# A change to a kernel

A Trainium2 kernel in raw Bass. Each change is traced through the code before it is run; then its result is given, and at the end why.

## The inputs

From the reference program:

~~~python
D_MODEL = 1024
BATCH = 1
SEQ = 256
DEPTH = 1
CHUNK = 64
Q_BLOCK = 128
SB_HEADS = 8
SB_HEAD_DIM = D_MODEL // SB_HEADS
SB_WIDTH = SB_HEADS * SB_HEAD_DIM
RET_HEADS = 4
RET_KEY_DIM = D_MODEL // RET_HEADS
RET_VAL_DIM = D_MODEL // RET_HEADS
RET_QK_WIDTH = RET_HEADS * RET_KEY_DIM
RET_WIDTH = RET_HEADS * RET_VAL_DIM
ROPE_BASE = 10000.0
EPS = 1e-6
SPLIT_SIZES = (SB_WIDTH, SB_WIDTH, SB_WIDTH, SB_WIDTH,
               RET_QK_WIDTH, RET_QK_WIDTH, RET_WIDTH, RET_WIDTH,
               D_MODEL, D_MODEL)
IN_COLS = sum(SPLIT_SIZES)
SPLIT_POINTS = tuple(int(v) for v in np.cumsum(SPLIT_SIZES)[:-1])
MLA_HEADS = 8
QK_NOPE = 64
QK_ROPE = 32
QK_HEAD = QK_NOPE + QK_ROPE
V_HEAD = 64
Q_LORA = 256
KV_LORA = 128
ROPE_THETA = 10000.0
RWKV_HEADS = 8
RWKV_HEAD = 64
RWKV_DIM = RWKV_HEADS * RWKV_HEAD
DECAY_LORA = 64
AAA_LORA = 64
GATE_LORA = 128
GN_EPS = 64e-5
PEER_HEADS = 8
N_KEYS = 128
N_EXPERTS = N_KEYS * N_KEYS
D_KEY = 256
HALF_KEY = D_KEY // 2
TOPK = 16
def setup_inputs(seed=0):
    out = dict(first_inputs(seed))
    for name, value in second_inputs(seed + 1).items():
        if name != "x":
            out[name + "_2"] = value
    return out
def setup_inputs(seed=0):
    import zlib
    import numpy as np
    out = dict(_drawn_inputs(seed))
    spreads = {}
    factors = {'b_merge': 8.0,
     'sb_q_gain': 8.0,
     'sb_k_gain': 8.0,
     'ret_out_gain': 3.529,
     'norm_mix_2': 5.083,
     'q_a_norm_2': 64.0,
     'w_uq_2': 17.644,
     'kv_a_norm_2': 64.0,
     'q_norm_2': 64.0,
     'k_norm_2': 64.0,
     'w_decay_up_2': 64.0,
     'w_aaa_up_2': 3.545,
     'aaa_base_2': 5.002,
     'k_k_2': 64.0,
     'k_a_2': 7.525,
     'r_k_2': 4.091,
     'ln_x_w_2': 64.0,
     'ln_x_b_2': 200.0,
     'norm_ffn_2': 39.168,
     'w_ukv_2': 5.022,
     'w_o_mla_2': 4.987,
     'decay_base_2': 8.0,
     'w_query_2': 8.0,
     'sub_keys1_2': 8.0,
     'sub_keys2_2': 8.0,
     'expert_down_2': 8.0,
     'expert_up_2': 8.0}
    for name, (base, spread) in spreads.items():
        noise = np.random.default_rng([zlib.crc32(name.encode()), seed]).standard_normal(out[name].shape)
        drawn = base * np.exp(spread * noise) if base else spread * noise
        out[name] = __import__('jax').numpy.asarray(drawn.astype(out[name].dtype))
    for name, factor in factors.items():
        out[name] = (out[name] * factor).astype(out[name].dtype)
    return out
~~~

## The kernel

This version passes the check below. Parts that the changes do not touch are left out, as marked.

~~~python
from contextlib import ExitStack
import numpy as np
import concourse.bass as bass
from concourse import mybir
from concourse.alu_op_type import AluOpType as ALU
F32 = mybir.dt.float32
I32 = mybir.dt.int32
U32 = mybir.dt.uint32
F32R = mybir.dt.float32r
ACT = mybir.ActivationFunctionType
AX = mybir.AxisListType.X
P = 128
S = 256
TT = S // P
D = 1024
KT = D // P
CW = 512
# ... lines 18 to 25 left out
N_KEYS, PEER_H, TOPK = 128, 8, 16
# ... lines 27 to 32 left out
def constants():
# ... lines 34 to 38 left out
    tok = np.arange(S, dtype=np.float32)[:, None]
# ... lines 40 to 43 left out
    full = np.arange(S)
# ... lines 45 to 64 left out
    c["iota"] = np.broadcast_to(t * 1.0, (P, P))
    inv = np.float32(10000.0) ** (-np.arange(ROPE // 2, dtype=np.float32) / np.float32(ROPE // 2))
    c["invf"] = np.broadcast_to(inv[None, :], (P, ROPE // 2))
    second = {k: np.asarray(v, np.float32) for k, v in c.items()}
    return first, second
def pack(tables):
    at, where = 0, {}
# ... lines 72 to 74 left out
    return np.ascontiguousarray(np.concatenate(list(tables.values()), 1)), where
class Banks:
    def __init__(self):
        self.used, self.at = [0] * 8, {}
    def use(self, key, b):
        assert key not in self.at, key
        self.at[key] = (b, self.used[b])
# ... lines 82 to 85 left out
        self.eng, self.sem, self.n = eng, sem, 0
    def settle(self, instruction):
        instruction.then_inc(self.sem, 1)
        self.n += 1
        self.eng.wait_ge(self.sem, self.n)
# ... lines 91 to 93 left out
def program(nc, ctx, I, out):
    pe, v, a, g, sp = nc.tensor, nc.vector, nc.scalar, nc.gpsimd, nc.sync
    def sem(name):
        return ctx.enter_context(nc.semaphore(name))
    psum = Banks()
    full = [sem(f"bank{b}_full") for b in range(8)]
    free = [sem(f"bank{b}_free") for b in range(8)]
    v_own, a_own, g_own = Own(v, sem("vector_own")), Own(a, sem("scalar_own")), Own(g, sem("pool_own"))
# ... lines 102 to 108 left out
    ada_in = [sem(f"ada{p}_in") for p in range(NP)]
# ... lines 110 to 130 left out
    y_centred, y_squared, y_summed, y_rooted, bonus_v, y_done = (
        sem("y_centred"), sem("y_squared"), sem("y_summed"), sem("y_rooted"), sem("bonus_v"), sem("y_done"))
    down_in, up_in = [sem(f"down{j}_in") for j in range(4)], [sem(f"up{j}_in") for j in range(4)]
    h_high_ready, h_low_ready = sem("h_high_ready"), sem("h_low_ready")
    down_high, down_low, up_high, up_low_dve, up_low_pool = (
# ... lines 136 to 142 stand in the diff
        n = int(np.prod(shape)) * 4
        t = nc.alloc_sbuf_tensor_at(name, [P, *shape], dt, offset=cursor[0])
        cursor[0] += (n + 31) // 32 * 32
        assert cursor[0] <= nc.sbuf_usable_end, (name, cursor[0])
        return t.ap()
    bank = [ctx.enter_context(nc.psum_tensor(f"bank{b}", [P, CW], F32)).ap() for b in range(8)]
    def fill(key, b):
        b, n = psum.use(key, b)
        if n:
            pe.wait_ge(free[b], n)
        return bank[b]
    def filled(key):
        return full[psum.at[key][0]]
    def emptied(key):
        return free[psum.at[key][0]]
    def held(eng, key):
        b, n = psum.at[key]
        eng.wait_ge(full[b], n + 1)
        return bank[b]
    def clear(eng, key):
        b, n = psum.at[key]
        eng.wait_ge(free[b], n + 1)
    side_next, block_next = [0], [0]
    def side(key):
        side_next[0] += 1
        return fill(key, 4 + (side_next[0] - 1) % 4)
    ident = carve("ident", P)
    hT_at = cursor[0]
    hT = carve("hT", KT, S)
    hT_flat = hT.rearrange("p k n -> p (k n)")
    slot_at = cursor[0]
    slot = [carve(f"slot{j}", KT * CW) for j in range(2)]
    stat = carve("stat", 192)
    col = carve("col", 3)
    cT, cs = carve("cT", KT), carve("cs", KT)
    gain1 = carve("gain1", KT)
    modT = carve("modT", 8, KT)
    lasting_top = cursor[0]
    X = carve("X", TT, D)
    gt = carve("gt", D)
    persistent_top = cursor[0]
    def table(name):
        src, where = (I["first"], I["first_at"]) if name in I["first_at"] else (I["second"], I["second_at"])
        at, n = where[name]
# ... lines 187 to 196 left out
    chunks += [(("query", c), I["w_query_2"][0], c * CW, CW) for c in range(4)]
    chunk_at = {name: i for i, (name, *_) in enumerate(chunks)}
# ... lines 199 to 205 left out
    def over_tokens(x, at, n):
        return x[:, at:at + n].unsqueeze(2).broadcast_to([P, n, P])
# ... lines 208 to 214 left out
    work_top = cursor[0]
    ada_w = [P1[:, p // 3, RQ + 2 * (p % 3):RQ + 2 * (p % 3) + 2, :].rearrange("p g d -> p (g d)")
             .rearrange("p (k n) -> p k n", k=KT) for p in range(NP)]
# ... lines 218 to 220 left out
    cursor[0] = work_top
# ... lines 222 to 232 left out
    cursor[0] = work_top
    oaT, obT = carve("oaT", KT, S), carve("obT", KT, S)
# ... lines 235 to 239 left out
    cursor[0] = persistent_top
# ... lines 241 to 249 left out
    mla_weights = cursor[0]
# ... lines 251 to 256 left out
    mu_at = cursor[0]
    mu = carve("mu", 3 * RD + 256)
    block2_top = cursor[0]
    lat = carve("lat", TT, Q_LORA + KV_LORA)
    latT = carve("latT", 3, S)
# ... lines 262 to 273 left out
    omT = hT_flat[:, 0:4 * S].rearrange("p (k n) -> p k n", k=4)
# ... lines 275 to 283 left out
    cursor[0] = block2_top
    RW = carve("RW", TT, 3 * RD + 256)
    beta, kappa = carve("beta", TT, RD), carve("kappa", TT, RD)
    arT = carve("arT", 4, 2, S)
    betaT, kappaT = carve("betaT", 4, S), carve("kappaT", 4, S)
    ldT = carve("ldT", 2, S)
    WT = carve("WT", 4, S)
    Gend = carve("Gend", 4, 4)
    temps = cursor[0]
    sg, a_, kk, kx = (carve(n, TT, RD) for n in ("sg", "a", "kk", "kx"))
    cursor[0] = mla_weights
    alpha, u0 = carve("alpha", TT, RD), carve("u0", TT, RD)
    cursor[0] = mu_at
# ... lines 297 to 305 left out
    cursor[0] = temps
    AT, BT, D1, D2, XI, YI, T1_ = (carve(n, TT, RH, RN) for n in ("AT", "BT", "D1", "D2", "XI", "YI", "T1_"))
    cursor[0] = temps
    ysq, yT, aside2 = carve("ysq", TT, RD), carve("yT", 4, S), carve("aside2", TT, D)
# ... lines 310 to 315 left out
    def both(x):
        return x.unsqueeze(1).broadcast_to([P, TT, RD])
    def by_head(x):
        return x.rearrange("p t (h d) -> p t h d", h=RH)
    def each(x):
        return x.unsqueeze(3).broadcast_to([P, TT, RH, RN])
    def mask(x, n=RH):
        return x.unsqueeze(1).broadcast_to([P, n, RN])
    def chunk(t, cp):
# ... lines 325 to 331 stand in the diff
    dT_high = [carve(f"dT_high{j}", KT, P) for j in range(2)]
    raw = [carve(f"raw{j}", KT, P) for j in range(2)]
    cursor[0] -= 2 * 4 * D
    up_hi = [carve(f"up_high{j}", D) for j in range(2)]
    hT_high = carve("hT_high", KT, S)
    gl = [carve(f"gl{j}", S) for j in range(2)]
    sel_at = cursor[0]
    A_high, A_low = ([carve(f"{n}{j}", S) for j in range(2)] for n in ("A_high", "A_low"))
    cursor[0] = sel_at
    selT = carve("selT", 3, S)
    iota = carve("iota_keys", P)
    coeff_at = max(cursor[0], sel_at + 4 * 4 * S)
    cursor[0] = hT_at
    hT_low = carve("hT_low", KT, S)
    cursor[0] = slot_at + 4 * KT * CW
# ... lines 347 to 353 stand in the diff
    keys, keysT = carve("keys", 2, P), carve("keysT", 2, P)
    qT, sc = carve("qT", 2 * PEER_H, S), carve("sc", TH, 2, N_KEYS)
    scv = sc.rearrange("p (t h) a n -> p t h a n", t=TT)
    peer_tmp = carve("peer_tmp", TT, D)
    s_now, s_rest = carve("s_now", HALVES, N_KEYS), carve("s_rest", HALVES, N_KEYS)
    best, which = carve("best", HALVES, TOPK), carve("which", HALVES, TOPK, dt=U32)
    cand, cand_rest = carve("cand", PAIRS, TOPK, TOPK), carve("cand_rest", PAIRS, TOPK * TOPK)
    best_sum, which_sum = carve("best_sum", PAIRS, TOPK), carve("which_sum", PAIRS, TOPK, dt=U32)
    top_v, top_at = carve("top_v", TH, TOPK), carve("top_at", TH, TOPK, dt=U32)
    top_key = carve("top_key", TH, 2, TOPK, dt=U32)
    gates = carve("gates", TH, TOPK)
    gate_norm = carve("gate_norm", TH)
# ... lines 366 to 373 stand in the diff
    def pe_turn(tag, tiles, size=4):
        for k in range(0, len(tiles), size):
            b = fill((tag, k // size), 4 + (k // size) % 4)
            for n in range(size):
                m = pe.transpose(b[:, n * P:(n + 1) * P], tiles[k + n], ident)
            m.then_inc(filled((tag, k // size)), 1)
    def pe_features(tag, tmp, base):
        for t in range(TT):
            pe.wait_ge(normed, base + t + 1)
            for k in range(0, KT, 4):
                b = fill((tag, t, k // 4), 4 + 2 * t + k // 4)
# ... lines 385 to 387 left out
    def pe_sums(key, lhs, w, t):
        b = block_next[0]
        block_next[0] = (b + 1) % 4
        sums = fill(key, b)[:, 0:w.shape[2]]
# ... lines 392 to 403 left out
    def pe_ada(i, q):
        for p in PIECES[q]:
            row = fill(("ada", i, p), 4 + p % 2)[0:1, 0:AW]
            pe.wait_ge(ada_summed, i * NP + p + 1)
            pe.matmul(row, lhsT=col[:, 0:1], rhs=ada_acc[p], start=True, stop=True).then_inc(filled(("ada", i, p)), 1)
    def pe_sb_turn(i, j):
        b = fill(("sbT", i, j), 4 + j)
# ... lines 411 to 415 left out
    def pe_sb_score(i, j):
        z, q, k = fill(("sbz", i, j), 6 + j), sb_T[j][:, 0, :], sb_T[j][:, 1, :]
# ... lines 418 to 421 left out
    def pe_sb_keep(i, j):
        z = fill(("sbk", i, j), 6 + j)
# ... lines 424 to 427 left out
    def pe_sb_weigh(i, j):
        o, w = fill(("sbo", i, j), 4 + j), sb_w[j]
# ... lines 430 to 434 left out
    def pe_ret_turn(i, j):
        pe.wait_ge(ret_rotated, 2 * i + j + 1)
        for qk in range(2):
            b = fill(("retT", i, j, qk), 4 + 2 * j + qk)
# ... lines 439 to 442 left out
    def pe_ret_score(i, j):
        z, q, k = fill(("retz", i, j), 4 + 2 * j), ret_T[j][:, 0], ret_T[j][:, 1]
# ... lines 445 to 449 left out
    def pe_ret_weigh(i, j):
        o, w = fill(("reto", i, j), 5 + 2 * j), ret_w[j]
# ... lines 452 to 456 left out
    def pe_first_block():
# ... lines 458 to 463 left out
        for i in range(4):
            for q in range(4):
                pe_block(("in", 2 * i + q // 2), hT, q % 2)
# ... lines 467 to 547 left out
        for half in range(2):
            for t in range(TT):
                pe_sums(("uq", half, t), latT, w_uq[:, :, half * n:(half + 1) * n], t)
        for half in range(2):
# ... lines 552 to 567 left out
    def pe_rwkv():
# ... lines 569 to 582 left out
        for t in range(TT):
            tok = slice(t * P, (t + 1) * P)
            for which in range(2):
# ... lines 586 to 588 left out
                pe.matmul(b, lhsT=ones_row[0:1, :], rhs=base_rows[0:1, which, :], start=False,
                          stop=True).then_inc(filled(("low", t, which)), 1)
# ... lines 591 to 655 left out
    def pe_states():
# ... lines 657 to 681 left out
        for c in range(4):
# ... lines 683 to 695 left out
            for h in range(RH):
                o = b[HALF[h % 2], h // 2 * RN:(h // 2 + 1) * RN]
                at = slice(h * RN, (h + 1) * RN)
# ... lines 699 to 703 left out
        for t in range(TT):
            b = side(("yd", t))
            for h in range(RH):
                for rows in HALF:
                    at = slice(h * RN, (h + 1) * RN)
# ... lines 709 to 719 left out
    def pe_mix():
# ... lines 721 to 736 left out
        for c in range(2):
            for t in range(TT):
                pe_block(("out2", c), hT, t)
    def pe_query():
        b = fill(("keysT",), 4)
# ... lines 742 to 748 left out
        for c in range(4):
            name = ("query", c)
            w = chunk_view(name)
            pe.wait_ge(chunk_in[chunk_at[name] % 2], 16 * (chunk_at[name] // 2 + 1))
            for t in range(2):
                b = block_next[0]
                block_next[0] = (b + 1) % 4
                sums = fill((*name, 0, t), b).rearrange("p (a n) -> p a n", a=2)
                for k2 in range(2):
                    for k in range(KT):
                        m = pe.matmul(sums[:, k2, :], lhsT=w[:, k, (2 * t + k2) * P:(2 * t + k2 + 1) * P], rhs=hT[:, k, :],
                                      start=(k == 0), stop=(k == KT - 1))
# ... lines 761 to 764 left out
            for t in range(TT):
                b = side(("score", c, t))
                o = b.rearrange("p (h a n) -> p h a n", h=2, a=2)
                for h in range(2):
                    for k2 in range(2):
                        m = pe.matmul(o[:, h, k2, :], lhsT=qT[:, 4 * c + 2 * h + k2, t * P:(t + 1) * P],
                                      rhs=keysT[:, k2, :], start=True, stop=True)
                m.then_inc(filled(("score", c, t)), 1)
    def pe_three(o, lhs, lhs_high, rhs, rhs_high, start, stop):
        pe.matmul(o, lhsT=lhs_high.bitcast(F32R), rhs=rhs_high.bitcast(F32R), start=start, stop=False,
                  skip_group_check=True)
        pe.matmul(o, lhsT=lhs_high.bitcast(F32R), rhs=rhs.bitcast(F32R), start=False, stop=False,
                  skip_group_check=True)
        return pe.matmul(o, lhsT=lhs.bitcast(F32R), rhs=rhs_high.bitcast(F32R), start=False, stop=stop,
                         skip_group_check=True)
    def pe_tile_turn(n):
        pe.wait_ge(down_in[n % 4], 16 * (n // 4 + 1))
        for k4 in range(2):
            b = fill(("turn", n, k4), 4 + k4)
            for k in range(4):
                m = pe.transpose(b[:, k * P:(k + 1) * P], down_tile[n % 4][:, (4 * k4 + k) * P:(4 * k4 + k + 1) * P], ident)
# ... lines 786 to 792 stand in the diff
            clear(pe, ("turn", n, 1))
        for k in range(KT):
# ... lines 795 to 838 stand in the diff
    pe_rwkv()
    pe_invert()
    pe_states()
    pe_mix()
# ... lines 843 to 854 left out
    def v_features(tag, tmp, gain, bias, base):
        for t in range(TT):
# ... lines 857 to 859 left out
            for k in range(2):
                key, to = (tag, t, k), hT[:, 4 * k:4 * k + 4, t * P:(t + 1) * P]
                b = held(v, key).rearrange("p (k n) -> p k n", k=4)
                v.tensor_tensor(to, b, over_tokens(gain, 4 * k, 4), ALU.mult).then_inc(emptied(key), 1)
                if bias is not None:
                    clear(v, key)
                    v.tensor_tensor(to, to, over_tokens(bias, 4 * k, 4), ALU.add).then_inc(h_biased, 1)
# ... lines 867 to 869 left out
    def v_ada_sum(i, q):
        for p in PIECES[q]:
# ... lines 872 to 875 left out
            for k in range(1, KT):
                m = v.scalar_tensor_tensor(ada_acc[p], ada_w[p][:, k, :], cs[:, k:k + 1], ada_acc[p], ALU.mult, ALU.add)
                if k < KT - 1:
# ... lines 879 to 886 left out
    def v_sb_norm(i, j):
# ... lines 888 to 890 left out
        v.tensor_tensor(sb_n[j], P1[:, :, Q_:K_ + 1, h * SB_D:(h + 1) * SB_D],
                        sb_sums[:, :, :, h:h + 1].broadcast_to([P, TT, 2, SB_D]), ALU.mult).then_inc(sb_normed, 1)
# ... lines 893 to 897 left out
    def v_sb_score(i, j):
        z = bank[6 + j]
# ... lines 900 to 902 left out
        v.tensor_tensor(diag, diag, lt.unsqueeze(1).broadcast_to([P, 2, P]), ALU.mult).then_inc(emptied(("sbz", i, j)), 1)
# ... lines 904 to 910 left out
    def v_ret_rotate(i, j):
        if i:
            held(v, ("retT", i - 1, j, 1))
        c, s = (x.unsqueeze(2).broadcast_to([P, TT, 2, P]) for x in (cos1, sin1))
# ... lines 915 to 929 left out
    def v_first_block():
        for k, x in enumerate((1.0, EPS, GN_EPS)):
# ... lines 932 to 975 left out
        at = slice(part * CW, (part + 1) * CW)
# ... lines 977 to 1094 left out
        for t, at in enumerate((slice(0, P), slice(P, 3 * P))):
# ... lines 1096 to 1116 left out
        for half in range(2):
            v_take(("uq", half, 0), Qm[:, 0, half * n:(half + 1) * n])
        for half in range(2):
            v_take(("ukv", half, 0), KVm[:, 0, half * CW:(half + 1) * CW])
        for half in range(2):
# ... lines 1122 to 1132 left out
        for dst, src, f, x, n, at in ((qh, Qv, 0, q_gain[:, 0:NOPE], NOPE, 0), (qh, Qv, 1, q_gain[:, NOPE:], ROPE, NOPE),
                                      (kh, KVv, 2, k_gain[:, 0:NOPE], NOPE, 0)):
# ... lines 1135 to 1220 left out
    def v_states():
# ... lines 1222 to 1228 left out
        for c in range(4):
# ... lines 1230 to 1241 left out
            v.tensor_tensor(states[:, c + 1], states[:, c + 1], Gend[:, :, c:c + 1].broadcast_to([P, 4, RN]),
# ... lines 1243 to 1253 left out
    def v_mix():
# ... lines 1255 to 1274 left out
        v_turn("m2T", by_tile(hT, KT), 4)
        for c in range(2):
            at = slice(c * CW, (c + 1) * CW)
# ... lines 1278 to 1285 left out
    def v_high(dst, src):
        return v.tensor_copy(dst.bitcast(F32R), src)
    def v_low(dst, src, high):
        return v.tensor_tensor(dst.bitcast(F32R), src, high, ALU.subtract)
    def v_query():
# ... lines 1291 to 1306 stand in the diff
        v_own.settle(m)
        for r in rows:
            v.max_index(at[:, r, 0:8], vals[:, r, 0:8], values[:, r])
            m = v.match_replace(rest[:, r], vals[:, r, 0:8], values[:, r], -3e38)
        v_own.settle(m)
        for r in rows:
            m = v.max(vals[:, r, 8:16], rest[:, r])
        v_own.settle(m)
# ... lines 1315 to 1335 stand in the diff
        v.tensor_copy(rank, rank_u)
        for x in range(2):
            m = v.tensor_copy(key_of[:, x], top_key[:, :, x, :])
        v_own.settle(m)
        ranks = iota[:, 0:TOPK].unsqueeze(1).unsqueeze(1).broadcast_to([P, TH, TOPK, TOPK])
        for x in range(2):
            v_own.settle(v.tensor_tensor(eq[x], ranks, rank[:, x].unsqueeze(3).broadcast_to([P, TH, TOPK, TOPK]), ALU.is_equal))
            v_own.settle(v.tensor_tensor(eq[x], eq[x], key_of[:, x].unsqueeze(2).broadcast_to([P, TH, TOPK, TOPK]), ALU.mult))
            v.tensor_reduce(sel_key[:, x], eq[x], AX, ALU.add)
        v.wait_ge(gate_exp, 1)
        v_own.settle(v.tensor_reduce(gate_norm, gates, AX, ALU.add))
        v_own.settle(v.reciprocal(gate_norm, gate_norm))
        v.tensor_tensor(gates, gates, gate_norm.unsqueeze(2).broadcast_to([P, TH, TOPK]), ALU.mult).then_inc(picks_ready, 1)
        for x in range(3):
            b = held(v, ("sel", x))
            v.tensor_copy(selT[:, x, :], b[:, 0:S]).then_inc(emptied(("sel", x)), 1)
        clear(v, ("sel", 2))
    def v_apply(turn, u):
        key = ("made", turn, u)
        b = held(v, key).rearrange("p (n a) -> p n a", n=4)
        to = C[:, 0:EARLY, turn * 16 + 4 * u:turn * 16 + 4 * u + 4].rearrange("p a n -> p n a")
# ... lines 1357 to 1392 stand in the diff
            b = held(v, key).rearrange("p (k n) -> p k n", k=4)
            v.wait_ge(down_high, 2 * n + k4 + 1)
            v_low(dT_low[n % 2][:, at, :], b, dT_high[n % 2][:, at, :]).then_inc(emptied(key), 1)
# ... lines 1396 to 1407 stand in the diff
            for half in range(2):
                at = slice(half * CW, (half + 1) * CW)
                v_own.settle(v.tensor_tensor(scaled[:, t, at], bank[2 * t + half], gt_back[:, at], ALU.mult))
                v.tensor_tensor(scaled[:, t, at], scaled[:, t, at], X_back[:, t, at], ALU.add).then_inc(scaled_ready, 1)
# ... lines 1412 to 1424 left out
    def a_take(key, dst):
        b = held(a, key)
        a.copy(dst, b[:, 0:dst.shape[1]]).then_inc(emptied(key), 1)
    def a_turn(tag, dst, n, size=4):
        for k in range(1, n, 2):
            b = held(a, (tag, k))
            a.copy(dst(k * size, size), b[:, 0:size * P].rearrange("p (k n) -> p k n", k=size)
# ... lines 1432 to 1441 left out
        at = i * (NP * AW) + p * AW
# ... lines 1443 to 1451 left out
    def a_sb_score(i, j):
        z = held(a, ("sbz", i, j))
        a_own.settle(a.activation(sb_e[j], z[:, 0:3 * P], ACT.Abs))
        a_own.settle(a.activation(sb_e[j], sb_e[j], ACT.Exp, scale=-1.0))
        a.activation(sb_e[j], sb_e[j], ACT.Ln, bias=col[:, 0:1]).then_inc(sb_softplus, 1)
    def a_sb_keep(i, j):
        clear(a, ("sbk", i, j))
        a.activation(sb_w[j], sb_w[j], ACT.Exp).then_inc(sb_weights, 1)
    def a_ret_turn(i, j):
        b = held(a, ("retT", i, j, 1))
        a.copy(ret_T[j][:, 1, :, :], b.rearrange("p (h n) -> p h n", h=2)).then_inc(emptied(("retT", i, j, 1)), 1)
    def a_ret_weigh(i, j):
        o = held(a, ("reto", i, j))
        h = 2 * i + j
        a.copy(P1[:, :, RQ, h * RET_D:(h + 1) * RET_D], o.rearrange("p (t d) -> p t d", t=TT)
# ... lines 1467 to 1571 left out
    def a_mla_turn(i, j):
        if j % 2 == 0:
            b = held(a, ("mlaT", i, j))
            a.copy(mla_T[j][0:QH].rearrange("p a n -> p (a n)"), b[0:QH, :]).then_inc(emptied(("mlaT", i, j)), 1)
    def a_mla_score(i, j):
        for t, at in enumerate((slice(0, P), slice(P, 3 * P))):
# ... lines 1578 to 1580 left out
    def a_mla_keys(i, j):
        if j % 2:
            b = held(a, ("mlak", i, j))
            a.copy(mla_s[j], b[:, 0:3 * P]).then_inc(emptied(("mlak", i, j)), 1)
    def a_mla():
# ... lines 1586 to 1597 left out
        for half in range(2):
            a_take(("uq", half, 1), Qm[:, 1, half * n:(half + 1) * n])
        for half in range(2):
            a_take(("ukv", half, 1), KVm[:, 1, half * CW:(half + 1) * CW])
        for half in range(2):
            for t in range(TT):
                clear(a, ("uq", half, t))
                clear(a, ("ukv", half, t))
# ... lines 1606 to 1609 left out
        for k, n in enumerate((NOPE, ROPE, NOPE)):
# ... lines 1611 to 1613 left out
        for i in range(2):
            for q, step in enumerate((None, a_mla_turn, a_mla_score, a_mla_keys)):
# ... lines 1616 to 1622 left out
    def a_rwkv():
# ... lines 1624 to 1637 left out
        for t in range(TT):
            b = held(a, ("upto", t))
            a.activation(rho[:, t, :], b, ACT.Exp).then_inc(decay_up, 1)
            a.activation(beta[:, t, :], b, ACT.Exp, scale=-1.0).then_inc(emptied(("upto", t)), 1)
            b = held(a, ("below", t))
            a.activation(alpha[:, t, :], b, ACT.Exp).then_inc(emptied(("below", t)), 1)
        b = held(a, ("gend",))
        a.activation(Gend.rearrange("p a c -> p (a c)"), b[:, 0:16], ACT.Exp).then_inc(emptied(("gend",)), 1)
# ... lines 1646 to 1664 left out
    def a_mix():
# ... lines 1666 to 1675 left out
        a_turn("m2T", by_tile(hT, KT), 4)
        for c in range(2):
            a_take(("out2", c, 0, 1), aside2[:, 1, c * CW:(c + 1) * CW])
    def a_query():
        a.wait_ge(x_added, 4)
        a_load(I["x_dram"].rearrange("(t p) d -> p t d", p=P), X, x_out)
        a_load(keys[:, 0, :], I["sub_keys1_2"][0], peer_in)
        a_load(keys[:, 1, :], I["sub_keys2_2"][0], peer_in)
# ... lines 1684 to 1692 stand in the diff
                       ).then_inc(emptied(("score", c, t)), 1)
# ... lines 1694 to 1734 stand in the diff
    a_rwkv()
    a_states()
    a_mix()
    a_query()
    a_experts()
    def g_rwkv():
# ... lines 1741 to 1752 left out
            clear(g, ("upto", t))
        g.tensor_tensor(kappa, kx, beta, ALU.mult).then_inc(keys_decayed, 1)
        g.wait_ge(y_centred, 1)
        g.wait_ge(bonus_ready, 1)
# ... lines 1757 to 1778 stand in the diff
    def s_start():
        sp.dma_start(X, I["x"][0].rearrange("(t p) d -> p t d", p=P)).then_inc(start_in, 16)
        sp.dma_start(ident, table("ident")).then_inc(start_in, 16)
        sp.dma_start(gain1, I["norm_gain"][0].rearrange("(k p) -> p k", p=P),
                     allow_slow_non_contiguous=True).then_inc(start_in, 16)
        sp.dma_start(cT, I["c_2"][0].rearrange("(k p) -> p k", p=P),
                     allow_slow_non_contiguous=True).then_inc(start_in, 16)
        sp.wait_ge(start_in, 64)
    def s_chunks():
        for i, (name, w, c0, n) in enumerate(chunks):
            if i > 1:
                held(sp, chunk_end[chunks[i - 2][0]])
            sp.dma_start(chunk_view(name), w[:, c0:c0 + n].rearrange("(k p) n -> p k n", p=P)).then_inc(chunk_in[i % 2], 16)
    def s_down(n):
# ... lines 1793 to 1816 stand in the diff
        sp.dma_start(gt_back, mod_dram[0, 5 * D:6 * D].partition_broadcast(P)).then_inc(x_in, 16)
        for t in range(TT):
            for half in range(2):
                at = slice(half * CW, (half + 1) * CW)
                sp.wait_ge(scaled_ready, 2 * t + half + 1)
                sp.dma_start(out[0, t * P:(t + 1) * P, at], scaled[:, t, at]).then_inc(out_done, 16)
        sp.wait_ge(out_done, 16 * 4)
# ... lines 1824 to 1826 left out
def kernel(**inputs):
# ... lines 1828 to 1830 left out
    arrays, I = {}, {}
    def give(name, a):
        arrays[f"in_{name}_dram"] = a
        I[name] = nc.dram_tensor(f"in_{name}_dram", a.shape, mybir.dt.from_np(a.dtype), kind="ExternalInput").ap()
# ... lines 1835 to 1839 left out
    I["x_dram"] = nc.dram_tensor("x_dram", [S, D], F32, kind="Internal").ap()
    I["mod_dram"] = nc.dram_tensor("mod_dram", [1, 6 * D], F32, kind="Internal").ap()
    out = nc.dram_tensor("out_dram", [1, S, D], F32, kind="ExternalOutput").ap()
    build(nc, I, out)
    return run_bass_kernel_spmd(nc, [arrays], core_ids=[0]).results[0]["out_dram"]
~~~

## The check

Each version is built for the chip and then run in the instruction-level simulator with its race detector on. The run must end, and the outputs must be finite and agree with the reference within bounds. A version can fail by a data race, a semaphore race, a deadlock, NaN or inf, wrong values, a read of memory that it has not written, or a refusal by the build. The simulator fills memory that was never written with NaN and refuses most reads of bytes that still belong to an earlier tile.

## Change 1, to the kernel above

~~~diff
--- before.py
+++ after.py
@@ -136,7 +136,7 @@
         sem("down_high"), sem("down_low"), sem("up_high"), sem("up_low_dve"), sem("up_low_pool"))
     weighed, tile_done = sem("weighed"), sem("tile_done")
     gate_shifted, gate_exp, picks_ready = sem("gate_shifted"), sem("gate_exp"), sem("picks_ready")
-    hot_made, hot_gated, c_copied = sem("hot_made"), sem("hot_gated"), sem("c_copied")
+    hot_made, c_copied, middle_out, middle_in = sem("hot_made"), sem("c_copied"), [sem(f"middle{j}_out") for j in range(2)], [sem(f"middle{j}_in") for j in range(2)]
     scaled_ready = sem("scaled_ready")
     cursor = [(nc.sbuf_base + 63) // 64 * 64]
     def carve(name, *shape, dt=F32):
@@ -325,7 +325,7 @@
         return slice((2 * t + cp) * RN, (2 * t + cp + 1) * RN)
     down_tile = [slot[0][:, j * D:(j + 1) * D] for j in range(4)]
     up_tile = [slot[1][:, j * D:(j + 1) * D] for j in range(4)]
-    cursor[0] = lasting_top
+    cursor[0] = slot_at + 4 * KT * CW
     hot = [carve(f"hot{j}", 2, 4, P) for j in range(4)]
     cursor[0] = lasting_top
     dT_low = [carve(f"dT_low{j}", KT, P) for j in range(2)]
@@ -347,7 +347,16 @@
     up_low = [carve(f"up_low{j}", D) for j in range(4)]
     cursor[0] = coeff_at
     C = carve("C", N_KEYS, S)
-    EARLY = 32
+    EARLY, MIDDLE = 32, 16
+    AHEAD = EARLY + MIDDLE
+    LATE = N_KEYS - AHEAD
+    gelu_dram = nc.dram_tensor("gelu_dram", [MIDDLE * P, S], F32, kind="Internal").ap()
+    others = [n // 2 + EARLY * (n % 2) for n in range(2 * MIDDLE)] + list(range(MIDDLE, EARLY))
+    late_by = [max(p - 2, 0) * LATE // (N_KEYS - 2) for p in range(N_KEYS + 1)]
+    ups = [AHEAD + late_by[p] if late_by[p + 1] > late_by[p] else others[p - late_by[p]] for p in range(N_KEYS)]
+    assert sorted(ups) == list(range(N_KEYS)) and max(ups[:2]) < AHEAD
+    fresh = [p for p in range(N_KEYS) if ups[p] >= EARLY]
+    fresh_at = {p: k for k, p in enumerate(fresh)}
     TH = TT * PEER_H
     HALVES, PAIRS = 4, 2
     cursor[0] = coeff_at + 4 * EARLY * S
@@ -366,8 +375,8 @@
     rank_u, rank = carve("rank_u", 2, TH, TOPK, dt=U32), carve("rank", 2, TH, TOPK)
     key_of = carve("key_of", 2, TH, TOPK)
     sel_key = carve("sel_key", 2, TH, TOPK)
-    eq = [carve(f"eq{j}", TH, TOPK, TOPK) for j in range(2)]
-    iota8 = iota.unsqueeze(1).unsqueeze(1).broadcast_to([P, 2, 4, P])
+    eq = [x.rearrange("p a n -> p (a n)").rearrange("p (a k r) -> p a k r", a=TH, k=TOPK) for x in (qT, sc.rearrange("p a b n -> p a (b n)"))]
+    iota4 = iota.unsqueeze(1).broadcast_to([P, 4, P])
     picks = [x.rearrange("p (t h) k -> p t (h k)", t=TT) for x in (sel_key[:, 0], sel_key[:, 1], gates)]
     cursor[0] = coeff_at
     X_back, gt_back, scaled = carve("X_back", TT, D), carve("gt_back", D), carve("scaled", TT, D)
@@ -786,7 +795,7 @@
             m.then_inc(filled(("turn", n, k4)), 1)
     def pe_tile_down(n):
         b = fill(("down", n), 6 + n % 2)[:, 0:S]
-        if n < EARLY:
+        if n < AHEAD:
             pe.wait_ge(down_low, 2 * n + 2)
         else:
             clear(pe, ("turn", n, 0))
@@ -795,44 +804,48 @@
             m = pe_three(b, dT_low[n % 2][:, k, :], dT_high[n % 2][:, k, :], hT_low[:, k, :], hT_high[:, k, :],
                          k == 0, k == KT - 1)
         m.then_inc(filled(("down", n)), 1)
-    def pe_tile_up(n):
-        pe.wait_ge(weighed, n + 1)
-        pe.wait_ge(up_low_dve, n + 1)
-        pe.wait_ge(up_low_pool, n + 1)
+    def pe_tile_up(p):
+        pe.wait_ge(weighed, p + 1)
+        pe.wait_ge(up_low_dve, p + 1)
+        pe.wait_ge(up_low_pool, p + 1)
         for t in range(TT):
             for half in range(2):
                 at = slice(half * CW, (half + 1) * CW)
-                m = pe_three(bank[2 * t + half], A_low[n % 2][:, t * P:(t + 1) * P], A_high[n % 2][:, t * P:(t + 1) * P],
-                             up_low[n % 4][:, at], up_hi[n % 2][:, at], n == 0, n == N_KEYS - 1)
+                m = pe_three(bank[2 * t + half], A_low[p % 2][:, t * P:(t + 1) * P], A_high[p % 2][:, t * P:(t + 1) * P],
+                             up_low[p % 4][:, at], up_hi[p % 2][:, at], p == 0, p == N_KEYS - 1)
         m.then_inc(tile_done, 1)
+    def pe_made(turn, u):
+        made = fill(("made", turn, u), u).rearrange("p (n a) -> p n a", n=4)
+        pe.wait_ge(hot_made, 4 * turn + u + 1)
+        for n in range(4):
+            m = pe.matmul(made[:, n, :], lhsT=hot[u][:, 1, n, :], rhs=hot[u][:, 0, n, :], start=True, stop=True)
+        m.then_inc(filled(("made", turn, u)), 1)
     def pe_experts():
         pe.wait_ge(h_low_ready, 1)
         pe_tile_turn(0)
         for n in range(EARLY):
-            if n + 1 < EARLY:
-                pe_tile_turn(n + 1)
+            pe_tile_turn(n + 1)
             pe_tile_down(n)
         pe.wait_ge(picks_ready, 1)
         for x in range(3):
-            b = fill(("sel", x), 4 + x)
+            b = fill(("sel", x), x)
             for t in range(TT):
                 m = pe.transpose(b[:, t * P:(t + 1) * P], picks[x][:, t, :], ident)
             m.then_inc(filled(("sel", x)), 1)
-        for turn in range(S // 16):
+        for n in range(EARLY, AHEAD):
             for u in range(4):
-                made = fill(("made", turn, u), 4 + u).rearrange("p (n a) -> p n a", n=4)
-                pe.wait_ge(hot_gated, 4 * turn + u + 1)
-                for n in range(4):
-                    m = pe.matmul(made[:, n, :], lhsT=hot[u][:, 1, n, :], rhs=hot[u][:, 0, n, :], start=True, stop=True)
-                m.then_inc(filled(("made", turn, u)), 1)
+                pe_made(n - EARLY, u)
+            if n + 1 < AHEAD:
+                pe_tile_turn(n + 1)
+            pe_tile_down(n)
         for b in range(4):
             fill(("acc", b), b)
-        for n in range(N_KEYS):
-            if EARLY <= n + 2 < N_KEYS:
-                pe_tile_turn(n + 2)
-            if EARLY <= n + 1 < N_KEYS:
-                pe_tile_down(n + 1)
-            pe_tile_up(n)
+        for p in range(N_KEYS):
+            if p + 2 < N_KEYS and ups[p + 2] >= AHEAD:
+                pe_tile_turn(ups[p + 2])
+            if p + 1 < N_KEYS and ups[p + 1] >= AHEAD:
+                pe_tile_down(ups[p + 1])
+            pe_tile_up(p)
     pe_first_block()
     pe_merge()
     pe_mla()
@@ -1291,16 +1304,9 @@
         b = held(v, ("keysT",))
         v.tensor_copy(keysT, b[:, 0:2 * P].rearrange("p (k n) -> p k n", k=2)).then_inc(emptied(("keysT",)), 1)
         v_features("h3", peer_tmp, modT[:, 7, :], modT[:, 3, :], 4)
-        for c in range(4):
-            b = held(v, ("query", c, 0, 0))
-            v.tensor_copy(qT[:, 4 * c:4 * c + 2, :], b.rearrange("p (a n) -> p a n", a=2)
-                          ).then_inc(emptied(("query", c, 0, 0)), 1)
-        for t in range(TT):
-            clear(v, ("query", 3, 0, t))
         v.wait_ge(h_biased, 8)
         v_high(hT_high, hT).then_inc(h_high_ready, 1)
         v.wait_ge(h_high_ready, 1)
-        v_low(hT_low, hT, hT_high).then_inc(h_low_ready, 1)
     def v_sixteen(rows, values, vals, at, rest):
         for r in rows:
             m = v.max(vals[:, r, 0:8], values[:, r])
@@ -1315,21 +1321,25 @@
         for r in rows:
             m = v.max_index(at[:, r, 8:16], vals[:, r, 8:16], rest[:, r])
         v_own.settle(m)
+    def v_top(c, t):
+        clear(v, ("score", c, t))
+        pairs = slice(t * PEER_H + c * PAIRS, t * PEER_H + (c + 1) * PAIRS)
+        v_own.settle(v.tensor_copy(s_now, sc[:, pairs, :, :].rearrange("p o a n -> p (o a) n")))
+        v_sixteen(range(HALVES), s_now, best, which, s_rest)
+        b4 = best.rearrange("p (o a) k -> p o a k", a=2)
+        v_own.settle(v.tensor_tensor(cand, b4[:, :, 0, :].unsqueeze(3).broadcast_to([P, PAIRS, TOPK, TOPK]),
+                                     b4[:, :, 1, :].unsqueeze(2).broadcast_to([P, PAIRS, TOPK, TOPK]), ALU.add))
+        v_sixteen(range(PAIRS), cand.rearrange("p o a b -> p o (a b)"), best_sum, which_sum, cand_rest)
+        v.tensor_copy(top_v[:, pairs, :], best_sum)
+        v.tensor_copy(top_key[:, pairs, :, :].rearrange("p o a k -> p (o a) k"), which)
+        v_own.settle(v.tensor_copy(top_at[:, pairs, :], which_sum))
     def v_picks():
         for c in range(4):
             for t in range(TT):
-                clear(v, ("score", c, t))
-        for i in range(TH // PAIRS):
-            pairs = slice(i * PAIRS, (i + 1) * PAIRS)
-            v_own.settle(v.tensor_copy(s_now, sc[:, pairs, :, :].rearrange("p o a n -> p (o a) n")))
-            v_sixteen(range(HALVES), s_now, best, which, s_rest)
-            b4 = best.rearrange("p (o a) k -> p o a k", a=2)
-            v_own.settle(v.tensor_tensor(cand, b4[:, :, 0, :].unsqueeze(3).broadcast_to([P, PAIRS, TOPK, TOPK]),
-                                         b4[:, :, 1, :].unsqueeze(2).broadcast_to([P, PAIRS, TOPK, TOPK]), ALU.add))
-            v_sixteen(range(PAIRS), cand.rearrange("p o a b -> p o (a b)"), best_sum, which_sum, cand_rest)
-            v.tensor_copy(top_v[:, pairs, :], best_sum)
-            v.tensor_copy(top_key[:, pairs, :, :].rearrange("p o a k -> p (o a) k"), which)
-            v_own.settle(v.tensor_copy(top_at[:, pairs, :], which_sum))
+                v_top(c, t)
+            if c == 1:
+                held(v, ("query", 3, 0, 1))
+                v_low(hT_low, hT, hT_high).then_inc(h_low_ready, 1)
         v.tensor_tensor(gates, top_v, top_v[:, :, 0:1].broadcast_to([P, TH, TOPK]), ALU.subtract).then_inc(gate_shifted, 1)
         v.tensor_scalar(rank_u[:, 0], top_at, 4, None, ALU.logical_shift_right)
         v_own.settle(v.tensor_scalar(rank_u[:, 1], top_at, 15, None, ALU.bitwise_and))
@@ -1357,36 +1367,47 @@
         v.wait_ge(c_copied, 4 * turn + u + 1)
         v.tensor_tensor(to, to, b[:, :, 0:EARLY], ALU.mult).then_inc(emptied(key), 1)
     def v_coefficients():
+        clear(v, ("down", EARLY - 1))
         for turn in range(S // 16):
             for u in range(4):
-                toks = slice(turn * 16 + 4 * u, turn * 16 + 4 * u + 4)
+                at = turn * 16 + 4 * u
                 if turn:
                     held(v, ("made", turn - 1, u))
-                v.tensor_tensor(hot[u], iota8, selT[:, 0:2, toks].unsqueeze(3).broadcast_to([P, 2, 4, P]),
-                                ALU.is_equal).then_inc(hot_made, 1)
+                v.tensor_tensor(hot[u][:, 1], iota4, selT[:, 1, at:at + 4].unsqueeze(2).broadcast_to([P, 4, P]), ALU.is_equal)
+                for n in range(4):
+                    m = v.tensor_scalar(hot[u][:, 0, n, :], iota, selT[:, 0, at + n:at + n + 1],
+                                        selT[:, 2, at + n:at + n + 1], ALU.is_equal, ALU.mult)
+                m.then_inc(hot_made, 1)
                 if turn:
                     v_apply(turn - 1, u)
         for u in range(4):
             v_apply(S // 16 - 1, u)
         for u in range(4):
             clear(v, ("made", S // 16 - 1, u))
-    def v_split_up(n):
-        v.wait_ge(up_in[n % 4], 16 * (n // 4 + 1))
-        if n > 1:
-            v.wait_ge(tile_done, n - 1)
-        v_high(up_hi[n % 2], up_tile[n % 4]).then_inc(up_high, 1)
-        v.wait_ge(up_high, n + 1)
-        v_low(up_low[n % 4][:, 0:CW], up_tile[n % 4][:, 0:CW], up_hi[n % 2][:, 0:CW]).then_inc(up_low_dve, 1)
-    def v_weigh(n):
+    def v_split_up(p):
+        v.wait_ge(up_in[p % 4], 16 * (p // 4 + 1))
+        if p > 1:
+            v.wait_ge(tile_done, p - 1)
+        else:
+            v.wait_ge(down_low, 2 * AHEAD)
+        v_high(up_hi[p % 2], up_tile[p % 4]).then_inc(up_high, 1)
+        v.wait_ge(up_high, p + 1)
+        v_low(up_low[p % 4][:, 0:CW], up_tile[p % 4][:, 0:CW], up_hi[p % 2][:, 0:CW]).then_inc(up_low_dve, 1)
+    def v_weigh(p):
+        n = ups[p]
         c = C[:, n:n + 1, :]
         if n < EARLY:
             A = c
         else:
-            A = gl[n % 2].unsqueeze(1)
-            clear(v, ("down", n))
+            k = fresh_at[p]
+            A = gl[k % 2].unsqueeze(1)
+            if n < AHEAD:
+                v.wait_ge(middle_in[n % 2], 16 * ((n - EARLY) // 2 + 1))
+            else:
+                clear(v, ("down", n))
             v_own.settle(v.tensor_tensor(A, A, c, ALU.mult))
-        v_own.settle(v_high(A_high[n % 2].unsqueeze(1), A))
-        v_low(A_low[n % 2].unsqueeze(1), A, A_high[n % 2].unsqueeze(1)).then_inc(weighed, 1)
+        v_own.settle(v_high(A_high[p % 2].unsqueeze(1), A))
+        v_low(A_low[p % 2].unsqueeze(1), A, A_high[p % 2].unsqueeze(1)).then_inc(weighed, 1)
     def v_tile_turn(n):
         for k4 in range(2):
             key, at = ("turn", n, k4), slice(4 * k4, 4 * k4 + 4)
@@ -1396,12 +1417,12 @@
     def v_experts():
         v_split_up(0)
         v_weigh(0)
-        for n in range(N_KEYS):
-            if EARLY <= n + 2 < N_KEYS:
-                v_tile_turn(n + 2)
-            if n + 1 < N_KEYS:
-                v_split_up(n + 1)
-                v_weigh(n + 1)
+        for p in range(N_KEYS):
+            if p + 2 < N_KEYS and ups[p + 2] >= AHEAD:
+                v_tile_turn(ups[p + 2])
+            if p + 1 < N_KEYS:
+                v_split_up(p + 1)
+                v_weigh(p + 1)
         v.wait_ge(tile_done, N_KEYS)
         v.wait_ge(x_in, 32)
         for t in range(TT):
@@ -1684,9 +1705,10 @@
         a_load(iota, table("iota"), peer_in)
         a_squares(peer_tmp, 4)
         for c in range(4):
-            b = held(a, ("query", c, 0, 1))
-            a.copy(qT[:, 4 * c + 2:4 * c + 4, :], b.rearrange("p (a n) -> p a n", a=2)
-                   ).then_inc(emptied(("query", c, 0, 1)), 1)
+            for t in range(2):
+                b = held(a, ("query", c, 0, t))
+                a.copy(qT[:, 4 * c + 2 * t:4 * c + 2 * t + 2, :], b.rearrange("p (a n) -> p a n", a=2)
+                       ).then_inc(emptied(("query", c, 0, t)), 1)
             for t in range(TT):
                 b = held(a, ("score", c, t))
                 a.copy(scv[:, t, 2 * c:2 * c + 2], b.rearrange("p (h a n) -> p h a n", h=2, a=2)
@@ -1694,41 +1716,56 @@
     def a_tile_turn(n):
         if n > 1:
             held(a, ("down", n - 2))
-        if 1 < n < EARLY:
+        if 1 < n < AHEAD:
             a.wait_ge(down_low, 2 * n - 2)
         for k4 in range(2):
             key, at = ("turn", n, k4), slice(4 * k4, 4 * k4 + 4)
             b = held(a, key).rearrange("p (k n) -> p k n", k=4)
             a.copy(dT_high[n % 2][:, at, :].bitcast(F32R), b).then_inc(down_high, 1)
-            if n < EARLY:
+            if n < AHEAD:
                 a.copy(raw[n % 2][:, at, :], b).then_inc(emptied(key), 1)
     def a_tile_gelu(n):
         b = held(a, ("down", n))[:, 0:S]
         if n < EARLY:
             to = C[:, n, :]
+        elif n < AHEAD:
+            to = gl[n % 2]
+            if n > EARLY + 1:
+                a.wait_ge(middle_out[n % 2], 16 * ((n - EARLY) // 2))
         else:
-            a.wait_ge(weighed, n - 1)
-            to = gl[n % 2]
+            k = fresh_at[ups.index(n)]
+            if k > 1:
+                a.wait_ge(weighed, fresh[k - 2] + 1)
+            to = gl[k % 2]
         a.activation(to, b, ACT.Gelu_apprx_tanh).then_inc(emptied(("down", n)), 1)
+        if EARLY <= n < AHEAD:
+            clear(a, ("down", n))
+            a.dma_start(gelu_dram[(n - EARLY) * P:(n - EARLY + 1) * P, :], to).then_inc(middle_out[n % 2], 16)
     def a_experts():
         a.wait_ge(x_out, 16)
         a_tile_turn(0)
         for n in range(EARLY):
-            if n + 1 < EARLY:
-                a_tile_turn(n + 1)
+            a_tile_turn(n + 1)
             a_tile_gelu(n)
-        a.wait_ge(gate_shifted, 1)
-        a.activation(gates, gates, ACT.Exp).then_inc(gate_exp, 1)
-        for turn in range(S // 16):
+            if n == EARLY - 1:
+                a.wait_ge(gate_shifted, 1)
+                a.activation(gates, gates, ACT.Exp).then_inc(gate_exp, 1)
+        for n in range(EARLY, AHEAD):
             for u in range(4):
+                turn = n - EARLY
                 b = held(a, ("made", turn, u)).rearrange("p (n a) -> p n a", n=4)
                 toks = slice(turn * 16 + 4 * u, turn * 16 + 4 * u + 4)
                 a.copy(C[:, EARLY:, toks].rearrange("p a n -> p n a"), b[:, :, EARLY:]).then_inc(c_copied, 1)
-        for n in range(N_KEYS):
-            if EARLY <= n + 2 < N_KEYS:
-                a_tile_turn(n + 2)
-            if EARLY <= n + 1 < N_KEYS:
-                a_tile_gelu(n + 1)
+            if n + 1 < AHEAD:
+                a_tile_turn(n + 1)
+            a_tile_gelu(n)
+        for j in range(2):
+            a.wait_ge(middle_out[j], 8 * MIDDLE)
+        for p in range(N_KEYS):
+            if p + 2 < N_KEYS and ups[p + 2] >= AHEAD:
+                a_tile_turn(ups[p + 2])
+            if p + 1 < N_KEYS and ups[p + 1] >= AHEAD:
+                a_tile_gelu(ups[p + 1])
     a_first_block()
     a_merge()
     a_mla()
@@ -1757,22 +1794,16 @@
         g.tensor_tensor(by_head(v_), by_head(v_), each(bonus_h), ALU.mult).then_inc(bonus_v, 1)
     def g_experts():
         g.wait_ge(x_out, 16)
-        for n in range(EARLY):
+        for n in range(AHEAD):
             for k4 in range(2):
                 at = slice(4 * k4, 4 * k4 + 4)
                 g.wait_ge(down_high, 2 * n + k4 + 1)
                 clear(g, ("turn", n, k4))
                 g.tensor_tensor(dT_low[n % 2][:, at, :].bitcast(F32R), raw[n % 2][:, at, :], dT_high[n % 2][:, at, :],
                                 ALU.subtract).then_inc(down_low, 1)
-        for turn in range(S // 16):
-            for u in range(4):
-                toks = slice(turn * 16 + 4 * u, turn * 16 + 4 * u + 4)
-                g.wait_ge(hot_made, 4 * turn + u + 1)
-                g.tensor_tensor(hot[u][:, 0], hot[u][:, 0], selT[:, 2, toks].unsqueeze(2).broadcast_to([P, 4, P]),
-                                ALU.mult).then_inc(hot_gated, 1)
-        for n in range(N_KEYS):
-            g.wait_ge(up_high, n + 1)
-            g.tensor_tensor(up_low[n % 4][:, CW:].bitcast(F32R), up_tile[n % 4][:, CW:], up_hi[n % 2][:, CW:],
+        for p in range(N_KEYS):
+            g.wait_ge(up_high, p + 1)
+            g.tensor_tensor(up_low[p % 4][:, CW:].bitcast(F32R), up_tile[p % 4][:, CW:], up_hi[p % 2][:, CW:],
                             ALU.subtract).then_inc(up_low_pool, 1)
     g_rwkv()
     g_experts()
@@ -1793,24 +1824,39 @@
         if n > 3:
             held(sp, ("turn", n - 4, 1))
         sp.dma_start(down_tile[n % 4], I["expert_down_2"][0][n * P:(n + 1) * P, :]).then_inc(down_in[n % 4], 16)
-    def s_up(n):
-        if n > 3:
-            sp.wait_ge(tile_done, n - 3)
-        sp.dma_start(up_tile[n % 4], I["expert_up_2"][0][n * P:(n + 1) * P, :]).then_inc(up_in[n % 4], 16)
+    def s_up(p):
+        if p > 3:
+            sp.wait_ge(tile_done, p - 3)
+        else:
+            held(sp, ("made", S // 16 - 1, p))
+        n = ups[p]
+        sp.dma_start(up_tile[p % 4], I["expert_up_2"][0][n * P:(n + 1) * P, :]).then_inc(up_in[p % 4], 16)
+    def s_middle(p):
+        k, n = fresh_at[p], ups[p] - EARLY
+        if k > 1:
+            sp.wait_ge(weighed, fresh[k - 2] + 1)
+        for j in range(2):
+            sp.wait_ge(middle_out[j], 8 * MIDDLE)
+        sp.dma_start(gl[k % 2], gelu_dram[n * P:(n + 1) * P, :]).then_inc(middle_in[n % 2], 16)
     def s_experts():
         held(sp, ("query", 3, 0, 0))
         held(sp, ("query", 3, 0, 1))
-        for n in range(4):
+        for n in range(AHEAD + 2):
             s_down(n)
-            s_up(n)
-        for n in range(4, EARLY + 4):
+        for p in range(4):
+            s_up(p)
+        for n in range(AHEAD + 2, AHEAD + 4):
             s_down(n)
-        for n in range(4, EARLY + 2):
-            s_up(n)
-        for n in range(EARLY + 2, N_KEYS):
-            s_up(n)
-            if n + 2 < N_KEYS:
-                s_down(n + 2)
+        for p in range(4):
+            if EARLY <= ups[p] < AHEAD:
+                s_middle(p)
+        for p in range(N_KEYS):
+            if p + 2 < N_KEYS and AHEAD <= ups[p + 2] < N_KEYS - 4:
+                s_down(ups[p + 2] + 4)
+            if p + 4 < N_KEYS:
+                if EARLY <= ups[p + 4] < AHEAD:
+                    s_middle(p + 4)
+                s_up(p + 4)
         sp.wait_ge(x_out, 16)
         sp.wait_ge(weighed, N_KEYS // 2)
         sp.dma_start(X_back, I["x_dram"].rearrange("(t p) d -> p t d", p=P)).then_inc(x_in, 16)
~~~

### Trace

1. Hunks in order.
- Semaphores: `hot_gated` goes; `middle_out[2]`, `middle_in[2]` come.
- `hot` moves from `lasting_top` to `slot_at + 4 * KT * CW`.
- `AHEAD` = 48, `gelu_dram`, order table `ups`, `fresh`, `fresh_at`.
- `eq` becomes views of `qT` and `sc`; `iota4` replaces `iota8`.
- PE: turn/down limit 48; up tiles by position p; `made` on banks 0-3, `sel` on banks 0-2; coefficient turns interleaved with tiles 32-47.
- Vector: `qT` copies removed, `v_low(hT_low...)` moved into `v_picks`, per-score `v_top`, new `hot` construction, `v_split_up`, `v_weigh`.
- Scalar: all `qT` copies, gelu 32-47 to `gl` and DRAM.
- Pool: 48 tiles, gating removed. SP: `s_up`, `s_middle`, new order.

2. Order table. `late_by[p] = max(p-2,0)*80//126`: [3]=0, [4]=1, [5]=1, [6]=2, [7]=3, [8]=3, [127]=79, [128]=80. `ups` starts 0, 32, 1, 48, 33, 49, 50, 2, 51, 52, 34 and ends at 127. The step is never above 1, so late keys come in ascending order, as do middle keys. 80 late and 48 others make 128; both asserts hold.

3. Does `hot` overlap live data? Each is 2*4*128*4 = 4096 bytes, so four fill `slot[1]`, exactly `up_tile[0..3]`. The earlier occupant is a query chunk; Vector passed `held(v, ("query", 3, 0, 1))` before any `hot` write. On the way out, `s_up(p)` for p<4 runs `held(sp, ("made", S // 16 - 1, p))`, and PE's last read of `hot[p]` precedes that increment. Ordered at both ends.

4. Can `hot` be rewritten too early, or read early? Turn t>0 first takes `held(v, ("made", turn - 1, u))`. Five Vector writes end in `m.then_inc(hot_made, 1)`, and the Trainium skill has Vector as strict FIFO. (iota==key)*gate is the former product. `selT` is settled by `clear(v, ("sel", 2))`.

5. Moved `hT_low`, which sits on `hT`: does a query matmul still read it? Group (3,0,1) is the last query group, and its full count is awaited at c==1. The Trainium skill says matmuls complete in program order. PE reaches it needing only Scalar (`qT`, score copies) and SP chunks, not Vector. No cycle there. The wait PE makes before score matmuls stands in left-out lines; Scalar still increments `emptied(("query", c, 0, t))` for both keys.

6. `eq` on `qT`/`sc`: 16*16*16 = 4096 elements, `qT` 16*256 and `sc` 16*2*128 the same. By then `clear(v, ("score", 3, 1))` shows PE's `qT` reads and Scalar's `sc` writes over, and the last `s_now` read is settled. `C[:, EARLY:]` covers them only after `made`, hence after `picks_ready` and the `sel` transposes. `v_top` pairs t*8+2c match `scv[:, t, 2*c:2*c+2]`.

7. Coefficient phase, one trip: turn 1, u 0. Vector: held made(0,0), hot, then `v_apply(0,0)` waits `c_copied` 1. PE's made(1,0) fills bank 0 after `emptied` of made(0,0). Scalar copies made(0,*) at n=32, then turn 33, gelu 32. PE at n=32: four made, turn 33, down 32. Pool supplies `down_low` 66. Scalar and Vector read one bank but `c_copied` separates them. Last trip n=47: four made, no turn, down 47. No engine awaits something behind it. Before it, Scalar's exp waits `gate_shifted` after gelu 31, and Vector's picks need only scores, so that clears too.

8. Middle gelu buffers. n=34 writes `gl[0]`: waits `middle_out[0]` 16, one transfer done. Each DMA follows `clear(a, ("down", n))`, so the activation has landed. Each semaphore gets 8*16 = 128 = `8 * MIDDLE`; both Scalar and SP await it before new writers. One DMA per semaphore is in flight, as the shared-semaphore warning of the Trainium skill wants.

9. Return path. `s_middle(1)`: k=0, `gl[0]`, `middle_in[0]` to 16; `v_weigh(1)` waits 16. Key 48 is k=1, `gl[1]`, by Scalar. `s_middle(4)`: key 33, k=2, `gl[0]`, waits `weighed` fresh[0]+1 = 2; `middle_in[1]`, awaited at 16. Key 34, p=10, waits on a later weigh than key 32's, then `middle_in[0]` 32. Writers SP and Scalar alternate on `gl` under the same fresh[k-2] rule.

10. Does SP stall? It issues downs 0-49 (49 needs turn 45), ups 0-3 (need made 15), downs 50 and 51, then middle 1. Loop p=0: middle 4 and up 4 (`tile_done` 1). p=1: down 52 needs turn 48, which PE issues at p=1. In general `s_middle(p+4)` waits weigh of at most p+2, whose up tile was issued earlier and whose late down tile is four late keys ahead. The last down is 123+4=127. No cycle found.

11. Tile buffers. `dT_high[n%2]`: `held(a, ("down", n - 2))`; raw n waits `down_low` 2n-2. At n=48, down 46 implies `down_low` 94, so Pool has finished with that half. `up_hi` lies on `raw`: p<2 now waits `down_low` 96. `A_high`/`A_low` lie on `selT` and `iota`, both now read only by Vector beforehand.

12. `X_back`, `gt_back` cover C rows 0-11, with `weighed` >= 64 awaited. At p=64, late_by is 39, so 25 others are weighed: rows 0-12. Besides, SP has already passed `tile_done` 124 in `s_up(127)`. `scaled` (rows 12-19) follows all tiles.

13. Bank counts: `acc` fills wait for made(15,u) emptied; start is p==0, stop p==127, in one chain per bank. `v_apply` on C's early rows follows `clear(v, ("down", EARLY - 1))`. The picks' scratch shrinks with `eq` gone; semaphores grow by three net.

14. Weighing: the riskiest new access is the DMA of up tiles into `slot[1]` over `hot`, closed by `held(sp, ("made", S // 16 - 1, p))`. Next is `gl` shared by SP and Scalar, closed by `weighed, fresh[k - 2] + 1`. Nothing fails in the printed lines; a pass is forecast, with residual doubt over left-out lines.

Verdict before the run: it passes the check (chance of passing: 87 in 100).

### Result

The version passed the check. It also gave the right result on a Trainium2 chip.

## Why change 1 passed

A near version failed with a semaphore race:

~~~text
SemaphoreRace: Activation (I-15283) waits for semaphore $232 middle_out >= 16, which can be met by Activation (I-15244) (incremented it to 16) and also by Activation (I-15264) (incremented it to 32): on hardware the wait may pass after either.
~~~

From that version to this one:

~~~diff
--- before.py
+++ after.py
@@ -137,5 +137,5 @@
     weighed, tile_done = sem("weighed"), sem("tile_done")
     gate_shifted, gate_exp, picks_ready = sem("gate_shifted"), sem("gate_exp"), sem("picks_ready")
-    hot_made, c_copied, middle_out, middle_in = sem("hot_made"), sem("c_copied"), sem("middle_out"), sem("middle_in")
+    hot_made, c_copied, middle_out, middle_in = sem("hot_made"), sem("c_copied"), [sem(f"middle{j}_out") for j in range(2)], [sem(f"middle{j}_in") for j in range(2)]
     scaled_ready = sem("scaled_ready")
     cursor = [(nc.sbuf_base + 63) // 64 * 64]
@@ -1403,5 +1403,5 @@
             A = gl[k % 2].unsqueeze(1)
             if n < AHEAD:
-                v.wait_ge(middle_in, 16 * (n - EARLY + 1))
+                v.wait_ge(middle_in[n % 2], 16 * ((n - EARLY) // 2 + 1))
             else:
                 clear(v, ("down", n))
@@ -1732,13 +1732,14 @@
             to = gl[n % 2]
             if n > EARLY + 1:
-                a.wait_ge(middle_out, 16 * (n - EARLY - 1))
+                a.wait_ge(middle_out[n % 2], 16 * ((n - EARLY) // 2))
         else:
             k = fresh_at[ups.index(n)]
-            a.wait_ge(weighed, fresh[k - 2] + 1)
+            if k > 1:
+                a.wait_ge(weighed, fresh[k - 2] + 1)
             to = gl[k % 2]
         a.activation(to, b, ACT.Gelu_apprx_tanh).then_inc(emptied(("down", n)), 1)
         if EARLY <= n < AHEAD:
             clear(a, ("down", n))
-            a.dma_start(gelu_dram[(n - EARLY) * P:(n - EARLY + 1) * P, :], to).then_inc(middle_out, 16)
+            a.dma_start(gelu_dram[(n - EARLY) * P:(n - EARLY + 1) * P, :], to).then_inc(middle_out[n % 2], 16)
     def a_experts():
         a.wait_ge(x_out, 16)
@@ -1759,5 +1760,6 @@
                 a_tile_turn(n + 1)
             a_tile_gelu(n)
-        a.wait_ge(middle_out, 16 * MIDDLE)
+        for j in range(2):
+            a.wait_ge(middle_out[j], 8 * MIDDLE)
         for p in range(N_KEYS):
             if p + 2 < N_KEYS and ups[p + 2] >= AHEAD:
@@ -1834,6 +1836,7 @@
         if k > 1:
             sp.wait_ge(weighed, fresh[k - 2] + 1)
-        sp.wait_ge(middle_out, 16 * MIDDLE)
-        sp.dma_start(gl[k % 2], gelu_dram[n * P:(n + 1) * P, :]).then_inc(middle_in, 16)
+        for j in range(2):
+            sp.wait_ge(middle_out[j], 8 * MIDDLE)
+        sp.dma_start(gl[k % 2], gelu_dram[n * P:(n + 1) * P, :]).then_inc(middle_in[n % 2], 16)
     def s_experts():
         held(sp, ("query", 3, 0, 0))
~~~

The riskiest place is the reuse of `gl[n % 2]` while its spill to `gelu_dram` may still be reading it. Two such DMAs can be in flight. In the near version both incremented one `middle_out`, and Scalar waited for `16 * (n - EARLY - 1)`. For n = 34 that is 16. The message says this wait can be met by I-15244, which brings the count to 16, and also by I-15264, which brings it to 32. These are likely the DMAs of tiles 32 and 33, with I-15283 the wait before tile 34.

The deciding rule comes from the message, and the Trainium skill's DMA page agrees: a DMA's engines finish independently, so on a shared semaphore the later DMA's partial increments can fill the count. Tile 34 could then overwrite `gl[0]` while tile 32 is still being copied.

The passing version waits on `middle_out[n % 2]` for `16 * ((n - EARLY) // 2)`. Tiles 32 and 34 count on `middle_out[0]`, tile 33 on `middle_out[1]`. Each DMA is issued only after the previous one on its semaphore has fully landed, so 16 has one meaning.

The same hunk adds `if k > 1:`. Without it key 48 (k = 1) would read `fresh[-1]`, which is 127, and wait for `weighed` 128. By the code that is a deadlock, not run: the race was reported first.

The trace in hindsight. The forecast was right. Step 8 decided it: it recounts 16 for n = 34, 128 per semaphore in total, and one DMA in flight on each, which is exactly what the near version lacked. Step 14 ranked `hot` under `up_tile` first and named `gl` only through `weighed`.

Step 5 is false in "needing only Scalar (`qT`, score copies) and SP chunks, not Vector": the query matmuls read `rhs=hT[:, k, :]` and the score matmuls `rhs=keysT[:, k2, :]`, both written by Vector. Those writes stand earlier in Vector's program, so there is still no cycle. Step 9 is loose in "Writers SP and Scalar alternate on `gl`": `gl[0]` is filled by SP for k = 0 and again for k = 2, and Scalar fills both buffers for keys 49 and 50. The `fresh[k - 2]` rule holds whoever writes. Step 5 also rests on the left-out wait before the score matmuls. The pass settles that doubt and step 10's "No cycle found" for this build.

To carry over. When a change spills alternating buffers by DMA, check for each wait on an intermediate count that every increment it does not count is ordered after the wait or after the increments it counts. Also work out the first indices of any `fresh[k - 2]` lookup by hand.
